# A change to a kernel

A Trainium2 kernel in raw Bass. Each change is traced through the code before it is run; then its result is given, and at the end why.

## The inputs

From the reference program:

~~~python
D_MODEL = 1024
BATCH = 1
SEQ = 2048
DEPTH = 1
CTX_LEN = 256
GRID_W = 64
D_INNER = 2 * D_MODEL
W_POOL = D_INNER // 2
W_SSD = D_INNER - W_POOL
POOL_WINDOWS = (2, 4, 8, 16)
N_POOL_GROUPS = len(POOL_WINDOWS)
POOL_GROUP_W = W_POOL // N_POOL_GROUPS
SSD_HEADDIM = 64
SSD_HEADS = W_SSD // SSD_HEADDIM
SSD_GROUPS = 4
SSD_HEADS_PER_GROUP = SSD_HEADS // SSD_GROUPS
D_STATE = 128
D_CONV = 4
CONV_LEFT = D_CONV // 2
CHUNK = 128
N_DIR = 2
GN = SSD_GROUPS * D_STATE
CONV_DIM = W_SSD + 2 * GN
OFF_POOL_Z = W_POOL
OFF_SSD_Z = 2 * W_POOL
OFF_XBC = 2 * W_POOL + W_SSD
OFF_DT = OFF_XBC + CONV_DIM
PROJ_DIM = OFF_DT + N_DIR * SSD_HEADS
EPS = 1e-6
_first_inputs = first_inputs
_narrow_inputs = first_inputs
CHUNK_2 = 64
D_MIX = D_MODEL
D_LRU = D_MIX // 2
D_ATTN = D_MIX - D_LRU
HEAD_DIM = 64
N_ATTN_HEADS = D_ATTN // HEAD_DIM
LRU_BLOCKS = 8
LRU_BLOCK_W = D_LRU // LRU_BLOCKS
CONV_W = 4
LRU_C = 8.0
Q_BLOCK = 128
N_IN = 2 * D_LRU + 4 * D_ATTN + N_ATTN_HEADS
def setup_inputs(seed=0):
    out = dict(first_inputs(seed))
    for name, value in second_inputs(seed + 1).items():
        if name != "x":
            out[name + "_2"] = value
    return out
def setup_inputs(seed=0):
    import zlib
    import numpy as np
    out = dict(_drawn_inputs(seed))
    spreads = {}
    factors = {'conv_b': 8.0, 'd_skip': 8.0, 'ssd_norm_w': 2.71, 'b_gate_a_2': 3.339}
    for name, (base, spread) in spreads.items():
        noise = np.random.default_rng([zlib.crc32(name.encode()), seed]).standard_normal(out[name].shape)
        drawn = base * np.exp(spread * noise) if base else spread * noise
        out[name] = __import__('jax').numpy.asarray(drawn.astype(out[name].dtype))
    for name, factor in factors.items():
        out[name] = (out[name] * factor).astype(out[name].dtype)
    return out
~~~

## The kernel

This version passes the check below. Parts that the changes do not touch are left out, as marked.

~~~python
from contextlib import ExitStack, contextmanager
import numpy as np
import concourse.bass as bass
from concourse import mybir
ALU = mybir.AluOpType
ACT = mybir.ActivationFunctionType
AX_X = mybir.AxisListType.X
F32 = mybir.dt.float32
F32R = mybir.dt.float32r
P = 128
D = 1024
KT = D // P
SEQ, CTX = 2048, 256
TOK = SEQ + CTX
LT, CT = SEQ // P, CTX // P
TT = LT + CT
CH = 512
NCH = SEQ // CH
EPS = 1e-6
W_HALF = 1024
HEADS, GROUPS, HPG, HD, NS = 16, 4, 4, 64, 128
NDH = 2 * HEADS
WINDOWS = (2, 4, 8, 16)
GRID_R, GRID_C = 32, 64
# ... lines 25 to 35 left out
        self.sem, self.base, self.local = sem, 0, 0
# ... lines 37 to 45 left out
        before = self.base + self.local
# ... lines 47 to 52 left out
class Kit:
    def __init__(self, nc):
        self.nc, self.in_use = nc, []
    def sbuf(self, ctx, name, shape, dt=F32):
        return ctx.enter_context(self.nc.sbuf_tensor(name, shape, dt))
    def psum(self, ctx, name, shape):
        return ctx.enter_context(self.nc.psum_tensor(name, shape, F32))
    def sem(self, name):
        self.in_use.append(self.nc.alloc_semaphore(name))
        return self.in_use[-1]
# ... lines 63 to 72 left out
        sb = lambda *args: kit.sbuf(ctx, *args)
# ... lines 74 to 322 left out
        self.turned, self.stored, self.func, self.scale, self.width = turned, stored, func, scale, width
# ... lines 324 to 327 left out
    def num(self, back=0):
        b = self.b0 - back
        return b if self.i is None else b + 2 * self.i
    def at(self, table, d=0):
        first = table[self.b0 + d]
        if self.i is None:
            return first
        rate = table[self.b0 + d + 2] - first
        for k in range(self.turns):
            assert table[self.b0 + d + 2 * k] == first + rate * k, (self.b0, d, k)
        return first + rate * self.i
RAW_W = 2 + SEQ + 3 + CTX + 1
CTX_AT = SEQ + 3
def project(nc, kit, a, s, name, kinds, plan, xT, w_dram, conv, has_ctx):
# ... lines 342 to 359 left out
    with ExitStack() as ctx:
        sb = lambda *args: kit.sbuf(ctx, *args)
# ... lines 362 to 389 left out
        def walk(eng, body, per=None):
# ... lines 391 to 403 left out
        with nc.Block() as block:
# ... lines 405 to 434 left out
                def body(w):
                    load_w(w, 2)
                    if kind_of[w.b0].how == "pool" and (w.b0 - kind_of[w.b0].first) % 2 == 0:
                        wait(sp, pool_ok, w.at(T_pool))
                        grp = (w.num() - kind_of[w.b0].first)
                        g0 = (w.b0 - kind_of[w.b0].first) // 2
                        g = g0 if w.i is None else g0 + w.i
                        if g0 == 0:
                            wait(sp, tok_out, 16 * T_tok[w.b0])
                        sp.dma_start(inv, a["inv_count"][g:g + 1, :].partition_broadcast(P) if isinstance(g, int)
                                     else a["inv_count"][bass.ds(g, 1), :].partition_broadcast(P)).then_inc(inv_in, 16)
                    if w.b0 >= 1:
                        stores(Where(w.b0 - 1, w.i, w.turns))
# ... lines 448 to 456 left out
            def _(act):
# ... lines 458 to 470 left out
                def body(w):
# ... lines 472 to 475 left out
                    for c in range(kd.chunks):
                        act.wait_ge(ch_ok, w.at(T_ch) + c + 1)
                        cols, width = chunk_cols(c)
# ... lines 479 to 495 left out
                        if kd.how == "conv":
                            at = conv.left + c * CH if c < NCH else conv.left + CTX_AT
# ... lines 498 to 500 left out
                        else:
                            at = c * CH if c < NCH else CTX_AT
                            act.activation(direct[n][:, at:at + width], src, kd.func,
                                           scale=kd.scale).then_inc(ev_ok, 1)
# ... lines 505 to 511 left out
            def _(v):
# ... lines 513 to 528 left out
                def step(ins):
                    dve.mark(ins)
                    v.wait_ge(dve.sem, dve.value)
                def conv_block(w):
# ... lines 533 to 535 left out
                    bias = conv.tab[:, bass.ds(conv.b_at + m, 1)] if w.i is not None \
# ... lines 537 to 547 left out
                def pool_block(w):
# ... lines 549 to 567 left out
                    rows = spans(box, u, GRID_R, lambda x, i, j: x[:, i:j, :])
# ... lines 569 to 573 left out
                def body(w):
                    kd = kind_of[w.b0]
                    low(w, 1)
                    if w.b0 >= 1:
                        read_groups(Where(w.b0 - 1, w.i, w.turns))
                    if kd.how == "conv":
                        conv_block(w)
                    if kd.how == "pool":
                        pool_block(w)
# ... lines 583 to 600 left out
            def _(pe):
                def turn(w, groups):
                    kd, n = kind_of[w.b0], w.b0 % 2
                    src = act_b if kd.how == "conv" else direct[n]
                    for g in groups:
                        if g == groups[0]:
                            if kd.how == "conv":
                                pe.wait_ge(silu_ok, w.at(T_conv, 1))
                            else:
                                pe.wait_ge(ev_ok, w.at(T_ch, 1))
                        wait(pe, te_ok, w.at(T_gr) + max(0, g - 2))
# ... lines 612 to 614 left out
                def body(w):
# ... lines 616 to 618 left out
                    for c in range(kd.chunks):
                        cols, width = chunk_cols(c)
                        if before is not None:
                            pe.wait_ge(ev_ok, w.at(T_ch, -1) + min(c, before.chunks - 1) + 1)
# ... lines 623 to 656 left out
def softplus(v, step, exp, out, x, t):
# ... lines 658 to 666 left out
    step(v.scalar_tensor_tensor(t[2], t[2], 1.0, t[0], ALU.add, ALU.mult))
    step(v.tensor_scalar(t[0], x, 0.0, None, ALU.max))
    step(v.scalar_tensor_tensor(out, t[2], 2.0, t[0], ALU.mult, ALU.add))
def ssd_decays(nc, kit, a, s, r):
    F = TT * NDH
    with ExitStack() as ctx:
        sb = lambda *args: kit.sbuf(ctx, *args)
        bias, alog = sb("dt_bias_row", [P, NDH]), sb("a_log_row", [P, NDH])
        xr, adt, tot = sb("dt_raw", [P, TT, NDH]), sb("adt", [P, TT, NDH]), sb("acum_end", [P, TT, NDH])
# ... lines 676 to 681 stand in the diff
        psE = kit.psum(ctx, "psE", [P, 2, 512])
        k = kit
# ... lines 684 to 690 stand in the diff
            def _(sp):
                for dst, src in ((bias[:], a["dt_bias"].partition_broadcast(P)), (alog[:], a["a_log"].partition_broadcast(P)),
                                 (xr[:], a["dt_tok"].rearrange("(t p) c -> p t c", p=P)),
                                 (sel[0][:], a["sel_last"]), (sel[1][:], a["sel_first"]),
# ... lines 695 to 705 stand in the diff
                act.activation(alog[:], alog[:], ACT.Exp).then_inc(e_done, 1)
                act.wait_ge(ek_ok, 1)
                act.activation(t[0][:], t[0][:], ACT.Exp).then_inc(e_done, 1)
                act.wait_ge(ac_ok, 4)
                act.activation(r.eac[:], r.acum[:], ACT.Exp).then_inc(e_done, 1)
                act.wait_ge(ek_ok, 2)
                act.activation(r.wst[:], t[0][:], ACT.Exp).then_inc(e_done, 1)
                act.activation(r.cdec[:], tot[:], ACT.Exp).then_inc(e_done, 1)
            @block.vector
            def _(v):
                def step(ins):
                    dve.mark(ins)
                    v.wait_ge(dve.sem, dve.value)
# ... lines 719 to 721 left out
                v.wait_ge(ld, 128)
# ... lines 723 to 735 left out
                v.tensor_tensor_scan(sums[:, 0, :], keepm[0][:], rows[:, 0, :], 0.0, ALU.mult, ALU.add).then_inc(scan_ok, 1)
                v.tensor_tensor_scan(sums[:, 1, ::-1], keepm[1][:, ::-1], rows[:, 1, ::-1], 0.0, ALU.mult,
                                     ALU.add).then_inc(scan_ok, 1)
                for d in range(2):
                    v.wait_ge(back_ok, d + 1)
                    v.tensor_copy(r.acum[:, :, d * HEADS:(d + 1) * HEADS],
                                  psB[:, d, 0:TT * HEADS].rearrange("p (t h) -> p t h", h=HEADS)).then_inc(ac_ok, 1)
                for d in range(2):
# ... lines 744 to 749 stand in the diff
                v.wait_ge(e_done, 4)
                v.tensor_tensor(r.wst[:], r.wst[:], r.dt[:], ALU.mult)
            @block.tensor
            def _(pe):
                pe.wait_ge(adt_ok, 1)
                for d in range(2):
                    for g in range(5):
                        q = 5 * d + g
# ... lines 758 to 762 left out
                for d in range(2):
                    pe.wait_ge(scan_ok, d + 1)
# ... lines 765 to 768 left out
                for d in range(2):
                    pe.wait_ge(ac_ok, d + 1)
                    pe.matmul(psE[:, d, 0:TT * HEADS].rearrange("p (t h) -> p t h", h=HEADS), sel[d][:],
                              r.acum[:, :, d * HEADS:(d + 1) * HEADS], start=True, stop=True).then_inc(end_ok, 1)
def heads_of(row):
    return row.unsqueeze(2).to_broadcast([P, HEADS, HD])
def by_head(t):
    return t.rearrange("p (h d) -> p h d", d=HD)
def ssd_states(nc, kit, a, s, r):
    STEPS = 19
    with ExitStack() as ctx:
        sb = lambda *args: kit.sbuf(ctx, *args)
        xs = [sb(f"st_xs{n}", [P, W_HALF]) for n in range(2)]
        bt = [sb(f"st_b{n}", [P, GROUPS * NS]) for n in range(2)]
        xw = [sb(f"st_xw{n}", [P, W_HALF]) for n in range(2)]
        mid = sb("st_mid", [P, W_HALF])
        psS = [kit.psum(ctx, f"psS{n}", [P, W_HALF]) for n in range(2)]
        k = kit
        ld = [k.sem(f"st_loaded{n}") for n in range(2)]
        zero_ok, xw_ok, s_ok, h_ok = (k.sem(f"st_{n}") for n in ("zeroed", "weighted", "summed", "state_ready"))
# ... lines 789 to 797 left out
        def walk(eng, body, count=0, tally=None):
# ... lines 799 to 810 left out
        with nc.Block() as block:
            @block.sync
            def _(sp):
                def load(j, n):
                    c = chunk(j)
                    if not isinstance(j, int) or j >= 2:
                        sp.wait_ge(s_ok, j - 1)
                    sp.dma_start(xs[n][:], tok(a["xs_tok"], c)).then_inc(ld[n], 16)
                    sp.dma_start(bt[n][:], tok(a["b_tok"], c)).then_inc(ld[n], 16)
# ... lines 820 to 827 left out
            def _(g):
                def body(j, half, n):
                    d = 0 if isinstance(j, int) and j >= 17 else 1
                    c = chunk(j)
                    weight = heads_of(one(r.wst, c)[:, d * HEADS:(d + 1) * HEADS])
                    g.wait_ge(ld[n], 32 * (half + 1))
                    if not isinstance(j, int) or j >= 2:
                        g.wait_ge(s_ok, j - 1)
                    g.tensor_tensor(by_head(xw[n][:]), by_head(xs[n][:]), weight, ALU.mult).then_inc(xw_ok, 1)
                walk(g, body)
            @block.tensor
            def _(pe):
                def body(j, half, n):
                    pe.wait_ge(xw_ok, j + 1)
                    if not isinstance(j, int) or j >= 2:
                        pe.wait_ge(h_ok, j - 1)
                    for grp in range(GROUPS):
                        mm = pe.matmul(psS[n][:, grp * 256:(grp + 1) * 256], bt[n][:, grp * NS:(grp + 1) * NS],
                                       xw[n][:, grp * 256:(grp + 1) * 256], start=True, stop=True)
                    mm.then_inc(s_ok, 1)
                walk(pe, body)
            @block.vector
            def _(v):
                v.memset(r.hb[:, 17, :], 0.0).then_inc(zero_ok, 1)
                v.memset(r.hf[0][:], 0.0).then_inc(zero_ok, 1)
                v.wait_ge(zero_ok, 2)
                def body(j, half, n):
                    c = chunk(j)
                    if isinstance(j, int) and j >= 17:
                        src, dst, d = r.hf[j - 17][:], r.hf[18 - j][:], 0
                    else:
                        src, dst, d = r.hb[:, c, :], r.hb[:, c - 1, :], 1
                    decay = heads_of(one(r.cdec, c)[:, d * HEADS:(d + 1) * HEADS])
                    v.wait_ge(s_ok, j + 1)
                    dve.mark(v.tensor_tensor(by_head(mid[:]), by_head(src), decay, ALU.mult))
                    v.wait_ge(dve.sem, dve.value)
                    v.tensor_tensor(dst, mid[:], psS[n][:], ALU.add).then_inc(h_ok, 1)
                    v.wait_ge(h_ok, j + 1)
                walk(v, body, 1, dve)
def ssd_outputs(nc, kit, a, s, r):
# ... lines 868 to 892 stand in the diff
            return t[c * P:(c + 1) * P, :] if isinstance(c, int) else t[bass.ds(c * P, P), :]
        def cols(t, c):
            t = t.rearrange("g n l -> n g l")
            return t[:, :, c * P:(c + 1) * P] if isinstance(c, int) else t[:, :, bass.ds(c * P, P)]
        def part(t, c, d):
            return t[:, c, d * HEADS:(d + 1) * HEADS]
# ... lines 899 to 1013 stand in the diff
                    pe.wait_ge(S["xw_ok"], c + 1)
                    if not first:
# ... lines 1016 to 1029 stand in the diff
                        pe.wait_ge(S["g_ok"], c)
                    offset(n, r.hf[n]).then_inc(S["off_f_ok"], 1)
                    pe.wait_ge(S["m_ok"], 2 * c + 2)
                    pe.wait_ge(S["xd_ok"], 3 * c + 3)
                    for q in range(2):
# ... lines 1035 to 1048 stand in the diff
                    early(2 * i + 2, i + 1, 0)
# ... lines 1050 to 1056 stand in the diff
        r = Names()
        r.dt, r.acum, r.eac, r.wst, r.cdec = (sb("ssd_" + n, [P, TT, NDH]) for n in ("dt", "acum", "eac", "wst", "cdec"))
        r.dskip = sb("ssd_dskip", [P, HEADS])
        ssd_decays(nc, kit, a, s, r)
        r.hb = sb("ssd_hb", [P, LT + 2, W_HALF])
        r.hf = [sb(f"ssd_hf{n}", [P, W_HALF]) for n in range(2)]
        ssd_states(nc, kit, a, s, r)
        ssd_outputs(nc, kit, a, s, r)
def walk_tiles(eng, body, tally=None, per=0):
# ... lines 1066 to 1084 left out
def mix_out(nc, kit, a, s):
    MT = 2 * KT
    with ExitStack() as ctx:
        sb = lambda *args: kit.sbuf(ctx, *args)
# ... lines 1089 to 1106 left out
        S = k.sems("m_", ("rows_in", "scaled", "w_hi_ok", "w_lo_ok", "ssq", "root4", "gs", "yp", "hi_p", "hi_g", "lo_p", "lo_g",
                  "pool", "turn_g", "turn_h", "half", "r", "sq", "root", "x1", "mv", "root2", "hn", "ev_a", "ev_v",
                  "d_in", "zp_in", "g_in", "x_in", "x1_out", "h2_out", "sum_ok"))
        p_in = [k.sem(f"m_piece_loaded{n}") for n in range(4)]
        dve = Tally(k.sem("m_dve_chain"))
        with nc.Block() as block:
            @block.sync
            def _(sp):
# ... lines 1115 to 1122 left out
                def load(t):
# ... lines 1124 to 1131 left out
                    sp.dma_start(g[:], rows_at(a["g_tok"], t)).then_inc(S["g_in"], 16)
# ... lines 1133 to 1135 left out
                def body(t, n):
                    if not ends(t) and not (isinstance(t, int) and t == LT - 2):
                        load(t + 2)
                    sp.wait_ge(S["x1"], t + 1)
                    if not ends(t):
                        sp.dma_start(xt[:], rows_at(a["x"], t + 1)).then_inc(S["x_in"], 16)
                    sp.dma_start(rows_at(a["x1"], t), rt[:]).then_inc(S["x1_out"], 16)
# ... lines 1143 to 1158 left out
            def _(act):
                for q in range(MT):
                    v_at = V_PSCALE + q if q < KT else V_SNORM + q - KT
                    act.wait_ge(S["scaled"], q + 1)
                    act.activation(w_hi[:, q, :], piece[q % 4][:], ACT.Copy,
                                   scale=s.cols1[:, v_at:v_at + 1]).then_inc(S["w_hi_ok"], 1)
                def squares(t):
# ... lines 1166 to 1173 left out
                    act.activation(st4[:, 1, :], st4[:, 0, :], ACT.Sqrt, scale=1.0 / 256,
                                   bias=s.eps[:, 0:1]).then_inc(S["root4"], 1)
# ... lines 1176 to 1182 left out
                def evacuate(t):
# ... lines 1184 to 1186 left out
                    for q in range(KT // 2):
                        ins = act.activation(tiles(h2t)[:, q, :], psH[:, q, :], ACT.Identity,
                                             scale=s.mod2[:, 1, q:q + 1], bias=s.mod2[:, 0, q:q + 1])
                    ins.then_inc(S["ev_a"], 1)
                def body(t, n):
                    if not ends(t):
                        squares(t + 1)
                        highs(t + 1, 1 - n)
                    if not starts(t):
                        evacuate(t - 1)
                    act.wait_ge(S["r"], 2 * (t + 1))
                    for q in range(2):
                        ins = act.activation(hn[:, q * CH:(q + 1) * CH], rt[:, q * CH:(q + 1) * CH], ACT.Square,
                                             accum_out=st1[:, q:q + 1])
                        ins.then_inc(S["sq"], 1)
                    act.wait_ge(S["sum_ok"], t + 1)
                    act.activation(st1[:, 3:4], st1[:, 2:3], ACT.Sqrt, scale=1.0 / D, bias=s.eps[:, 0:1]).then_inc(S["root"], 1)
                    act.wait_ge(S["mv"], t + 1)
                    act.activation(st1[:, 5:6], mv[:, 1:2], ACT.Sqrt, bias=s.eps[:, 1:2]).then_inc(S["root2"], 1)
# ... lines 1206 to 1211 left out
                def step(ins):
                    dve.mark(ins)
                    v.wait_ge(dve.sem, dve.value)
# ... lines 1215 to 1289 left out
            def _(pe):
                def front(t, n):
# ... lines 1292 to 1323 left out
                def body(t, n):
                    half(t, n, 0)
                    if not ends(t):
                        front(t + 1, 1 - n)
                    if not starts(t):
                        turned_norm(t - 1)
                    half(t, n, 1)
# ... lines 1331 to 1335 left out
def split_h2(nc, kit, a, hT):
    hi, lo = hT
    with ExitStack() as ctx:
        h = [kit.sbuf(ctx, f"h2_raw{n}", [P, SEQ]) for n in range(2)]
        ld = [kit.sem(f"h2_loaded{n}") for n in range(2)]
# ... lines 1341 to 1373 left out
def lru(nc, kit, a, s):
    NT = W2 // P
    with ExitStack() as ctx:
        sb = lambda *args: kit.sbuf(ctx, *args)
        xc, rr, ii, rt, zr = (sb(f"l_{n}", [P, NT, SEQ]) for n in ("xc", "gate_a", "gate_x", "root", "zr"))
        inv = [sb(f"l_inv{n}", [P, SEQ]) for n in range(2)]
        dec = [sb(f"l_decay{n}", [P, SEQ]) for n in range(2)]
# ... lines 1381 to 1383 left out
        ones = sb("l_ones", [P, 2])
# ... lines 1385 to 1388 left out
        S = k.sems("l_", ("w_zero", "w_in", "gate", "sig", "ask", "exp", "halfc", "tanh", "root", "ix", "u", "h",
                          "sq", "hz", "out", "sum", "rms"))
        x_in, z_in = [k.sem(f"l_x_loaded{n}") for n in range(NT)], k.sem("l_z_loaded")
# ... lines 1392 to 1455 left out
                def step(ins):
                    dve.mark(ins)
                    v.wait_ge(dve.sem, dve.value)
# ... lines 1459 to 1483 left out
        sb = lambda *args: kit.sbuf(ctx, *args)
# ... lines 1485 to 1487 left out
        rows, one, sums = sb("f_rows", [NH2, SEQ]), sb("f_ones", [NH2, SEQ]), sb("f_sums", [NH2, SEQ])
        whole = sb("f_scaled", [NH2, SEQ])
        parts = [sb(f"f_part{n}", [NH2, SEQ], F32R) for n in range(2)]
        S = kit.sems("f_", ("fl_in", "ask", "exp", "soft", "soft_out", "rows_in", "sums", "out"))
# ... lines 1492 to 1511 left out
                def step(ins):
                    dve.mark(ins)
                    v.wait_ge(dve.sem, dve.value)
# ... lines 1515 to 1525 left out
                v.tensor_copy(parts[0][:], whole[:]).then_inc(S["sums"], 1)
                v.wait_ge(S["sums"], 1)
                v.tensor_tensor(parts[1][:], whole[:], parts[0][:].bitcast(F32), ALU.subtract).then_inc(S["sums"], 1)
def attention(nc, kit, a, s, y):
    VD, QT = HD2 + 1, SEQ // P
# ... lines 1531 to 1539 left out
    with ExitStack() as ctx:
        sb = lambda *args: kit.sbuf(ctx, *args)
        rk, rq = sb("t_k_raw", [P, SEQ]), sb("t_q_raw", [P, SEQ])
        KA, QA = ([sb(f"t_{m}{n}", [P, SEQ], F32R) for n in range(2)] for m in ("KA", "QA"))
        KB, QB = ([sb(f"t_{m}{n}", [KB_ROWS, SEQ], F32R) for n in range(2)] for m in ("KB", "QB"))
# ... lines 1545 to 1548 left out
        causal, full = sb("t_causal", [P, 2, P]), sb("t_full", [P, P])
        ident_r, mask_q, mask_k = sb("t_ident", [P, P], F32R), sb("t_mask_q", [P, P], F32R), sb("t_mask_k", [P, 2 * P], F32R)
# ... lines 1551 to 1553 left out
        psS = [kit.psum(ctx, f"t_psS{n}", [P, 2, CH]) for n in range(2)]
        psO = kit.psum(ctx, "t_psO", [VD, CH])
        psX = kit.psum(ctx, "t_psX", [P, CH])
        turned_y = psX[:, 0:4 * VD].rearrange("p (t d) -> p t d", d=VD)
        S = kit.sems("t_", ("tables_in", "ready", "raw_in", "act_split", "dve_split", "first", "first_read", "max",
                            "x_turned", "x_read", "logits", "prob", "pv", "out_read", "spare"))
        row_in = [kit.sem(f"t_rows_loaded{n}") for n in range(2)]
# ... lines 1561 to 1569 left out
        with nc.Block() as block:
# ... lines 1571 to 1589 left out
                def rows(h, n):
                    g.dma_start(KM[n][HD2:HD2 + 2, :], a["forget"][h]).then_inc(row_in[n], 16)
                    g.dma_start(KB[n][HD2:HD2 + 2, :], a["forget"][h]).then_inc(row_in[n], 16)
                    g.dma_start(va[n][:, :, 0:HD2], heads_v[h]).then_inc(row_in[n], 16)
# ... lines 1594 to 1716 left out
            def _(v):
                def step(ins):
                    dve.mark(ins)
                    v.wait_ge(dve.sem, dve.value)
                def split(h, n, k):
                    cols = slice(k % 2 * (SEQ // 2), (k % 2 + 1) * (SEQ // 2))
# ... lines 1723 to 1787 left out
                v.tensor_copy(mask_k[:, 0:P], full[:]).then_inc(S["ready"], 1)
# ... lines 1789 to 1800 left out
def out2(nc, kit, a, s, y):
    NT = W2 // P
    with ExitStack() as ctx:
        sb = lambda *args: kit.sbuf(ctx, *args)
        w_hi, w_lo = sb("o_w_hi", [P, 2 * NT, D], F32R), sb("o_w_lo", [P, 2 * NT, D], F32R)
        gate, gain, bias = (sb(f"o_{n}", [P, D]) for n in ("gate", "gain", "bias"))
# ... lines 1807 to 1816 left out
        bn, mv, st = sb("o_bn", [P, 2, 6]), sb("o_mv", [P, 2]), sb("o_st", [P, 2])
        psA, psR = (kit.psum(ctx, f"o_ps{n}", [P, 2, CH]) for n in "AR")
        psG = [kit.psum(ctx, f"o_psG{n}", [P, NT, P]) for n in range(2)]
        S = kit.sems("o_", ("rows_in", "scaled", "w_hi", "w_lo", "za_in", "za", "sq", "root", "ya", "turn", "hi_r",
                            "hi_a", "lo_r", "lo_a", "prod", "res", "mv", "root2", "norm", "y"))
# ... lines 1822 to 1824 left out
        half = LT // 2
        def walk(eng, body, tally=None, per=0):
# ... lines 1827 to 1838 left out
        def late(t):
            return not isinstance(t, int) or t >= 2
        with nc.Block() as block:
# ... lines 1842 to 1855 left out
                def body(t, i, n):
                    sp.wait_ge(S["y"], t + 1)
                    sp.dma_start(rows_at(a["out"], t), x[n][:]).then_inc(out[n], 16)
                    if not isinstance(t, int) or t < LT - 2:
                        sp.wait_ge(out[n], 16 * (i + 1))
                        load(t + 2, n)
# ... lines 1862 to 1867 left out
                def body(t, i, n):
                    g.wait_ge(S["norm"], t + 1)
                    g.tensor_tensor(x[n][:], x[n][:], bias[:], ALU.add).then_inc(S["y"], 1)
# ... lines 1871 to 1873 left out
            def _(act):
                for q in range(2 * NT):
                    v_at = V2_NLRU + q
                    act.wait_ge(S["scaled"], q + 1)
                    act.activation(w_hi[:, q, :], piece[q % 2][:], ACT.Copy,
                                   scale=s.cols2[:, v_at:v_at + 1]).then_inc(S["w_hi"], 1)
# ... lines 1880 to 1894 left out
                def body(t, i, n):
                    if not ends(t):
                        highs(t + 1, i + n, 1 - n)
                    act.wait_ge(S["mv"], t + 1)
                    act.activation(st[:, 0:1], mv[:, 1:2], ACT.Sqrt, bias=s.eps[:, 1:2]).then_inc(S["root2"], 1)
# ... lines 1900 to 1903 left out
                def step(ins):
                    dve.mark(ins)
                    v.wait_ge(dve.sem, dve.value)
# ... lines 1907 to 1968 left out
                def body(t, i, n):
                    if not ends(t):
                        turn(t + 1, 1 - n)
                    pe.wait_ge(S["lo_r"], t + 1)
                    pe.wait_ge(S["lo_a"], t + 1)
                    if not starts(t):
                        pe.wait_ge(S["res"], t)
                    for m, acc in enumerate((psR, psA)):
                        for h in range(2):
                            for q in range(m * NT, (m + 1) * NT):
                                for j, (yy, w) in enumerate(((yh, w_hi), (yh, w_lo), (yl, w_hi))):
                                    mm = pe.matmul(acc[:, h, :], yy[n][:, q, :], w[:, q, h * CH:(h + 1) * CH],
                                                   start=(q == m * NT and j == 0), stop=(q == (m + 1) * NT - 1 and j == 2))
                        mm.then_inc(S["prod"], 1)
# ... lines 1983 to 1985 left out
def packed(inputs):
    i = {k: np.asarray(v) for k, v in inputs.items()}
    tiles = lambda v: np.ascontiguousarray(v.reshape(-1, P).T)
    def rows(w):
        return w.reshape(-1, P, w.shape[1]).transpose(1, 0, 2)
# ... lines 1991 to 2010 left out
    upper = (r[:, None] <= r[None, :]).astype(f)
    return {
        "x": i["x"][0], "ctx": i["ctx"][0], "cols1": cols1, "cols2": cols2, "ident": np.eye(P, dtype=f),
        "c3": np.ascontiguousarray(c3.reshape(KT, P, 3).transpose(1, 0, 2)),
        "wada": blocks(wada, 256), "gate_bias": np.concatenate([i["b_ada"][0, 2 * D:], i["b_ada_2"][0, 2 * D:]]).reshape(8, 256),
        "w_in": blocks(w_in, P), "w_in_2": blocks(w_in_2, P), "inv_count": inv,
        "sel_last": np.outer(r == P - 1, np.ones(P)).astype(f), "sel_first": np.outer(r == 0, np.ones(P)).astype(f),
        "keep_fwd": np.tile((np.arange(TOK) % P != 0).astype(f), (HEADS, 1)),
# ... lines 2019 to 2024 stand in the diff
        "pool_w": np.ascontiguousarray(i["pool_w"][0].reshape(4, 2, P, 256).transpose(2, 0, 1, 3)),
        "w_out": np.ascontiguousarray(rows(i["w_out"][0])), "final_norm": i["final_norm_w"].reshape(1, D),
        "b_fgate": np.repeat(i["b_fgate_2"][0], P // NH2).reshape(P, 1),
        "w_gate_a": i["w_gate_a_2"][0], "w_gate_x": i["w_gate_x_2"][0],
        "w_out_2": np.ascontiguousarray(rows(i["w_out_2"][0])),
        "ln_gain": i["ln_gain_2"][0].reshape(1, D), "ln_bias": i["ln_bias_2"][0].reshape(1, D),
    }
# ... lines 2032 to 2038 stand in the diff
def tables(nc, kit, a, s):
    ok = kit.sem("tables_loaded")
    with nc.Block() as block:
        @block.sync
        def _(sp):
            for dst, src in ((s.cols1, a["cols1"]), (s.cols2, a["cols2"]), (s.ident, a["ident"])):
                sp.dma_start(dst[:], src).then_inc(ok, 16)
            sp.wait_ge(ok, 48)
# ... lines 2047 to 2051 left out
    kit, s = Kit(nc), Names()
    with ExitStack() as keep:
        s.cols1, s.cols2 = kit.sbuf(keep, "cols1", [P, P]), kit.sbuf(keep, "cols2", [P, 64])
        s.ident = kit.sbuf(keep, "ident", [P, P])
# ... lines 2056 to 2087 left out
~~~

## The check

Each version is built for the chip and then run in the instruction-level simulator with its race detector on. The run must end, and the outputs must be finite and agree with the reference within bounds. A version can fail by a data race, a semaphore race, a deadlock, NaN or inf, wrong values, a read of memory that it has not written, or a refusal by the build. The simulator fills memory that was never written with NaN and refuses most reads of bytes that still belong to an earlier tile. The race detector takes semaphore waits and drains, with what follows from them, as order. Queue order serves between TensorE's matmuls and transposes, except in the row-tile case below; on another engine it does not order a compute instruction's write after an earlier compute instruction's read, whatever the distance. It also counts as data races, when nothing orders them, two engines on one PSUM bank and 32-partition quadrant, reads included; two matmuls from different row tiles of one tiling mode into one bank and quadrant; and two Pool instructions in which different Q7 cores both read or both write the same 16 partitions, the cores being counted from each operand's start partition. A wait on an engine's compute instruction covers its earlier compute instructions. Most reads of SBUF or PSUM bytes last written under another tensor's name are refused, padding included.

## Change 1, to the kernel above

~~~diff
--- before.py
+++ after.py
@@ -676,6 +676,7 @@
         t = [sb(f"sp_tmp{n}", [P, TT, NDH]) for n in range(3)]
         sel = [sb(f"sel_{n}", [P, P]) for n in ("last", "first")]
         rows, sums = sb("adt_rows", [HEADS, 2, TOK]), sb("acum_rows_sb", [HEADS, 2, TOK])
+        parts = [sb(f"acum_part{n}", [HEADS, 2, TOK], F32R) for n in range(2)]
         keepm = [sb(f"chunk_keep{n}", [HEADS, TOK]) for n in range(2)]
         psA = [kit.psum(ctx, f"psA{n}", [HEADS, 4, P]) for n in range(2)]
         psB = kit.psum(ctx, "psB", [P, 2, 512])
@@ -684,7 +685,7 @@
         ld, ek_ok, e_done = k.sem("d_loaded"), k.sem("d_exp_asked"), k.sem("d_exp_done")
         adt_ok, tr_ok, rd_ok = k.sem("d_adt_ready"), k.sem("d_rows_turned"), k.sem("d_rows_read")
         scan_ok, back_ok, ac_ok, end_ok = (k.sem(n) for n in ("d_scanned", "d_sums_turned", "d_acum_ready", "d_ends_ready"))
-        st = k.sem("d_rows_stored")
+        st, part_ok = k.sem("d_rows_stored"), k.sem("d_part_ready")
         dve = Tally(k.sem("d_dve_chain"))
         with nc.Block() as block:
             @block.sync
@@ -695,11 +696,12 @@
                                  (keepm[0][:], a["keep_fwd"]), (keepm[1][:], a["keep_bwd"]),
                                  (r.dskip[:], a["d_skip"].partition_broadcast(P))):
                     sp.dma_start(dst, src).then_inc(ld, 16)
-                sp.wait_ge(scan_ok, 2)
-                for d in range(2):
-                    sp.dma_start(a["acum_rows"][:, d * HEADS:(d + 1) * HEADS, :].rearrange("t h l -> h t l"),
-                                 sums[:, d].rearrange("h (t l) -> h t l", l=P)).then_inc(st, 16)
-                sp.wait_ge(st, 32)
+                for m in range(2):
+                    sp.wait_ge(part_ok, m + 1)
+                    for d in range(2):
+                        sp.dma_start(a["acum_rows"][m, :, d * HEADS:(d + 1) * HEADS, :].rearrange("t h l -> h t l"),
+                                     parts[m][:, d].rearrange("h (t l) -> h t l", l=P).bitcast(F32)).then_inc(st, 16)
+                sp.wait_ge(st, 64)
             @block.scalar
             def _(act):
                 act.wait_ge(ld, 128)
@@ -744,6 +746,10 @@
                     v.wait_ge(end_ok, d + 1)
                     v.tensor_copy(tot[:, :, d * HEADS:(d + 1) * HEADS],
                                   psE[:, d, 0:TT * HEADS].rearrange("p (t h) -> p t h", h=HEADS)).then_inc(ac_ok, 1)
+                v.wait_ge(scan_ok, 2)
+                v.tensor_copy(parts[0][:], sums[:]).then_inc(part_ok, 1)
+                v.wait_ge(part_ok, 1)
+                v.tensor_tensor(parts[1][:], sums[:], parts[0][:].bitcast(F32), ALU.subtract).then_inc(part_ok, 1)
                 v.wait_ge(ac_ok, 4)
                 step(v.tensor_tensor(t[0][:], tot[:], r.acum[:], ALU.subtract))
                 v.nop().then_inc(ek_ok, 1)
@@ -868,25 +874,27 @@
     with ExitStack() as ctx:
         sb = lambda *args: kit.sbuf(ctx, *args)
         two = lambda name, shape: [sb(f"{name}{n}", shape) for n in range(2)]
-        rowb, xs, bt, zt = two("y_decay", [P, NDH, P]), two("y_xs", [P, W_HALF]), two("y_b", [P, 512]), two("y_z", [P, W_HALF])
+        dec, xs, bt, zt = two("y_decay", [P, NDH, P]), two("y_xs", [P, W_HALF]), two("y_b", [P, 512]), sb("y_z", [P, W_HALF])
+        seg_r, seg_l = sb("y_seg_r", [10, NDH * P], F32R), sb("y_seg_l", [10, 8, P], F32R)
         bT, cT = two("y_bT", [P, GROUPS, P]), two("y_cT", [P, GROUPS, P])
         xd = two("y_xd", [P, 2, W_HALF])
-        xw, xk = two("y_xw", [P, W_HALF]), sb("y_xskip", [P, W_HALF])
-        cbm = two("y_cb", [P, 2, GROUPS, P])
-        y, t2 = two("y_out", [P, W_HALF]), sb("y_t2", [P, W_HALF])
-        mid = sb("y_mid", [P, W_HALF])
-        tri = sb("y_masks", [P, 2, P])
+        xw, xk = sb("y_xw", [P, W_HALF]), sb("y_xskip", [P, W_HALF])
+        cb = two("y_cb", [P, GROUPS, P])
+        y, tmp = sb("y_out", [P, W_HALF]), sb("y_tmp", [P, W_HALF])
+        tri, tri_r = sb("y_masks", [P, 2, P]), sb("y_masks_r", [P, 2, P], F32R)
+        ident_r = sb("y_ident", [P, P], F32R)
         psCB = kit.psum(ctx, "psCB", [P, GROUPS, P])
+        psE = kit.psum(ctx, "psSeg", [P, 4, P])
         psS = kit.psum(ctx, "psSt", [P, W_HALF])
         psY = kit.psum(ctx, "psY", [P, W_HALF])
         psO = kit.psum(ctx, "psO", [P, W_HALF])
         k = kit
-        names = ("xw_ok", "xd_ok", "cb_ok", "cbm_ok", "s_ok", "h_ok", "segf_ok", "expf_ok", "expb_ok", "m_ok",
-                 "off_f_ok", "off_b_ok", "t1_ok", "t2_ok", "yd_ok", "g_ok", "relu_ok")
+        names = ("xw_ok", "xd_ok", "cb_ok", "cbm_ok", "s_ok", "h_ok", "seg_ok", "exp_ok", "m_ok", "ready",
+                 "off_f_ok", "off_b_ok", "t1_ok", "t2_ok", "yd_ok", "g_ok")
         S = k.sems("y_", names)
         ld = [k.sem(f"y_loaded{n}") for n in range(2)]
-        st = [k.sem(f"y_stored{n}") for n in range(2)]
-        mk_in = k.sem("y_masks_loaded")
+        st, z_in = k.sem("y_stored"), k.sem("y_z_loaded")
+        mk_in, const_in, row_in = k.sem("y_masks_loaded"), k.sem("y_seg_constants_loaded"), k.sem("y_seg_rows_loaded")
         dve = Tally(k.sem("y_dve_chain"))
         NC = LT
         def tokens(t, c):
@@ -899,115 +907,133 @@
         with nc.Block() as block:
             @block.sync
             def _(sp):
-                sp.dma_start(tri[:, 0], a["upper"]).then_inc(mk_in, 16)
-                sp.dma_start(tri[:, 1], a["lower"]).then_inc(mk_in, 16)
+                sp.dma_start(tri[:, 0], a["causal_turned"]).then_inc(mk_in, 16)
+                sp.dma_start(tri[:, 1], a["causal"]).then_inc(mk_in, 16)
                 def load(c, n):
-                    row = a["acum_rows"][c:c + 1] if isinstance(c, int) else a["acum_rows"][bass.ds(c, 1)]
-                    sp.dma_start(rowb[n][:].rearrange("p h l -> p (h l)"),
-                                 row.rearrange("o h l -> o (h l)").partition_broadcast(P)).then_inc(ld[n], 16)
                     for dst, src in ((xs[n][:], tokens(a["xs_tok"], c)), (bt[n][:], tokens(a["b_tok"], c)),
-                                     (zt[n][:], tokens(a["z_tok"], c)), (bT[n][:], cols(a["bT"], c)), (cT[n][:], cols(a["cT"], c))):
+                                     (bT[n][:], cols(a["bT"], c)), (cT[n][:], cols(a["cT"], c))):
                         sp.dma_start(dst, src).then_inc(ld[n], 16)
-                def store(c, n):
+                def store(c, n, last=False):
                     sp.wait_ge(S["g_ok"], c + 1)
-                    sp.dma_start(tokens(a["g_tok"], c), y[n][:]).then_inc(st[n], 16)
+                    sp.dma_start(tokens(a["g_tok"], c), y[:]).then_inc(st, 16)
+                    if not last:
+                        sp.dma_start(zt[:], tokens(a["z_tok"], c + 1)).then_inc(z_in, 16)
                 load(0, 0)
+                sp.dma_start(zt[:], tokens(a["z_tok"], 0)).then_inc(z_in, 16)
                 load(1, 1)
                 with sp.Fori(0, NC // 2 - 1) as i:
                     for n in range(2):
                         store(2 * i + n, n)
                         load(2 * i + n + 2, n)
                 for n in range(2):
-                    store(NC - 2 + n, n)
-                for n in range(2):
-                    sp.wait_ge(st[n], 16 * NC // 2)
+                    store(NC - 2 + n, n, n == 1)
+                sp.wait_ge(st, 16 * NC)
             @block.gpsimd
             def _(g):
-                with g.Fori(0, NC // 2) as i:
+                def rows(c):
+                    at = (lambda m: a["acum_rows"][m, c]) if isinstance(c, int) else \
+                        (lambda m: a["acum_rows"][m, bass.ds(c, 1)].rearrange("o h l -> (o h) l"))
+                    for m in range(2):
+                        g.dma_start(seg_r[m:m + 1, :].rearrange("o (h l) -> o h l", l=P),
+                                    at(m).rearrange("(o h) l -> o h l", o=1)).then_inc(row_in, 16)
+                        g.dma_start(seg_l[2 + 4 * m:6 + 4 * m], at(m).rearrange("(q j) l -> j q l", j=4)).then_inc(row_in, 16)
+                def body(c, half, n, last):
+                    g.wait_ge(ld[n], 80 * (half + 1))
+                    if not isinstance(c, int) or c > 0:
+                        g.wait_ge(S["s_ok"], c)
+                    g.tensor_tensor(by_head(xw[:]), by_head(xs[n][:]), heads_of(part(r.wst, c, 0)),
+                                    ALU.mult).then_inc(S["xw_ok"], 1)
+                    for d in range(2):
+                        g.tensor_tensor(by_head(xd[n][:, d, :]), by_head(xs[n][:]), heads_of(part(r.dt, c, d)),
+                                        ALU.mult).then_inc(S["xd_ok"], 1)
+                    if not isinstance(c, int) or c > 0:
+                        g.wait_ge(S["t1_ok"], c)
+                    g.tensor_tensor(by_head(xk[:]), by_head(xs[n][:]), heads_of(r.dskip[:]),
+                                    ALU.mult).then_inc(S["xd_ok"], 1)
+                    if not last:
+                        rows(c + 1)
+                g.dma_start(seg_r[:], a["seg_r"]).then_inc(const_in, 16)
+                g.dma_start(seg_l[:], a["seg_l"]).then_inc(const_in, 16)
+                g.wait_ge(const_in, 32)
+                rows(0)
+                g.wait_ge(S["exp_ok"], 1)
+                for n in range(2):
+                    body(n, 0, n, False)
+                with g.Fori(1, NC // 2 - 1) as i:
                     for n in range(2):
-                        c = 2 * i + n
-                        g.wait_ge(ld[n], 96 * (i + 1))
-                        g.tensor_tensor(by_head(xw[n][:]), by_head(xs[n][:]), heads_of(part(r.wst, c, 0)),
-                                        ALU.mult).then_inc(S["xw_ok"], 1)
-                        for d in range(2):
-                            g.tensor_tensor(by_head(xd[n][:, d, :]), by_head(xs[n][:]), heads_of(part(r.dt, c, d)),
-                                            ALU.mult).then_inc(S["xd_ok"], 1)
-                        g.wait_ge(S["t1_ok"], c)
-                        g.tensor_tensor(by_head(xk[:]), by_head(xs[n][:]), heads_of(r.dskip[:]),
-                                        ALU.mult).then_inc(S["xd_ok"], 1)
+                        body(2 * i + n, i, n, False)
+                for n in range(2):
+                    body(NC - 2 + n, NC // 2 - 1, n, n == 1)
             @block.scalar
             def _(act):
-                with act.Fori(0, NC // 2) as i:
+                def body(c, half, n):
+                    for q in range(8):
+                        act.wait_ge(S["seg_ok"], 8 * c + q + 1)
+                        if q == 0 and (not isinstance(c, int) or c > 1):
+                            act.wait_ge(S["yd_ok"], c - 1)
+                        act.activation(dec[n][:, 4 * q:4 * q + 4, :], psE[:], ACT.Exp).then_inc(S["exp_ok"], 1)
+                for n in range(2):
+                    body(n, 0, n)
+                with act.Fori(1, NC // 2) as i:
                     for n in range(2):
-                        c = 2 * i + n
-                        act.wait_ge(ld[n], 96 * (i + 1))
-                        for h in range(HEADS, NDH):
-                            ins = act.activation(rowb[n][:, h, :], rowb[n][:, h, :], ACT.Relu, scale=-1.0,
-                                                 bias=r.acum[:, c, h:h + 1])
-                        ins.then_inc(S["relu_ok"], 1)
-                        act.wait_ge(S["relu_ok"], c + 1)
-                        act.activation(rowb[n][:, HEADS:NDH, :], rowb[n][:, HEADS:NDH, :], ACT.Exp,
-                                       scale=-1.0).then_inc(S["expb_ok"], 1)
-                        act.wait_ge(S["segf_ok"], c + 1)
-                        act.activation(rowb[n][:, 0:HEADS, :], rowb[n][:, 0:HEADS, :], ACT.Exp).then_inc(S["expf_ok"], 1)
+                        body(2 * i + n, i, n)
             @block.vector
             def _(v):
                 def step(ins):
                     dve.mark(ins)
                     v.wait_ge(dve.sem, dve.value)
                 def front(c, half, n):
-                    v.wait_ge(ld[n], 96 * (half + 1))
-                    for h in range(HEADS):
-                        ins = v.tensor_scalar(rowb[n][:, h, :], rowb[n][:, h, :], r.acum[:, c, h:h + 1], 0.0,
-                                              ALU.subtract, ALU.min)
-                    ins.then_inc(S["segf_ok"], 1)
                     v.wait_ge(S["cb_ok"], c + 1)
-                    for d in range(2):
-                        ins = v.tensor_tensor(cbm[n][:, d], psCB[:], tri[:, d].unsqueeze(1).to_broadcast([P, GROUPS, P]),
-                                              ALU.mult)
-                        ins.then_inc(S["cbm_ok"], 1)
+                    v.tensor_copy(cb[n][:], psCB[:]).then_inc(S["cbm_ok"], 1)
                     if not isinstance(c, int) or c > 0:
                         v.wait_ge(S["h_ok"], c)
-                    step(v.tensor_tensor(by_head(mid[:]), by_head(r.hf[n][:]), heads_of(part(r.cdec, c, 0)), ALU.mult))
+                    step(v.tensor_tensor(by_head(tmp[:]), by_head(r.hf[n][:]), heads_of(part(r.cdec, c, 0)), ALU.mult))
                     v.wait_ge(S["s_ok"], c + 1)
                     if not isinstance(c, int) or c > 0:
                         v.wait_ge(S["off_f_ok"], c)
-                    v.tensor_tensor(r.hf[1 - n][:], mid[:], psS[:], ALU.add).then_inc(S["h_ok"], 1)
-                    for d, e in enumerate((S["expf_ok"], S["expb_ok"])):
-                        v.wait_ge(e, c + 1)
-                        v.wait_ge(S["cbm_ok"], 2 * c + d + 1)
-                        m = rowb[n][:, d * HEADS:(d + 1) * HEADS, :].rearrange("p (g q) l -> p g q l", g=GROUPS)
-                        v.tensor_tensor(m, m, cbm[n][:, d].unsqueeze(2).to_broadcast([P, GROUPS, HPG, P]),
+                    v.tensor_tensor(r.hf[1 - n][:], tmp[:], psS[:], ALU.add).then_inc(S["h_ok"], 1)
+                def products(c, n):
+                    v.wait_ge(S["cbm_ok"], c + 1)
+                    for d in range(2):
+                        v.wait_ge(S["exp_ok"], 8 * c + 4 * d + 4)
+                        m = dec[n][:, d * HEADS:(d + 1) * HEADS, :].rearrange("p (g q) l -> p g q l", g=GROUPS)
+                        v.tensor_tensor(m, m, cb[n][:].unsqueeze(2).to_broadcast([P, GROUPS, HPG, P]),
                                         ALU.mult).then_inc(S["m_ok"], 1)
                 def back(c, half, n):
                     v.wait_ge(S["off_f_ok"], c + 1)
-                    if not isinstance(half, int) or half > 0:
-                        v.wait_ge(st[n], 16 * half)
-                    step(v.tensor_tensor(by_head(y[n][:]), by_head(psO[:]), heads_of(part(r.eac, c, 0)), ALU.mult))
+                    if not isinstance(c, int) or c > 0:
+                        v.wait_ge(st, 16 * c)
+                    step(v.tensor_tensor(by_head(y[:]), by_head(psO[:]), heads_of(part(r.eac, c, 0)), ALU.mult))
                     v.wait_ge(S["yd_ok"], c + 1)
-                    v.tensor_tensor(y[n][:], y[n][:], psY[:], ALU.add).then_inc(S["t1_ok"], 1)
+                    v.tensor_tensor(y[:], y[:], psY[:], ALU.add).then_inc(S["t1_ok"], 1)
                     v.wait_ge(S["off_b_ok"], c + 1)
-                    step(v.tensor_tensor(by_head(t2[:]), by_head(psO[:]), heads_of(part(r.eac, c, 1)), ALU.mult))
-                    step(v.tensor_tensor(y[n][:], y[n][:], t2[:], ALU.add))
-                    v.tensor_tensor(y[n][:], y[n][:], zt[n][:], ALU.mult).then_inc(S["g_ok"], 1)
+                    v.wait_ge(S["h_ok"], c + 1)
+                    step(v.tensor_tensor(by_head(tmp[:]), by_head(psO[:]), heads_of(part(r.eac, c, 1)), ALU.mult))
+                    step(v.tensor_tensor(y[:], y[:], tmp[:], ALU.add))
+                    v.wait_ge(z_in, 16 * (c + 1))
+                    v.tensor_tensor(y[:], y[:], zt[:], ALU.mult).then_inc(S["g_ok"], 1)
                 v.wait_ge(mk_in, 32)
+                v.tensor_copy(tri_r[:], tri[:]).then_inc(S["ready"], 1)
+                v.tensor_copy(ident_r[:], s.ident[:]).then_inc(S["ready"], 1)
                 front(0, 0, 0)
+                products(0, 0)
                 front(1, 0, 1)
                 back(0, 0, 0)
+                products(1, 1)
                 with v.Fori(1, NC // 2) as i:
                     with dve.turn(i - 1, 8, NC // 2 - 1):
-                        front(2 * i, i, 0)
-                        back(2 * i - 1, i - 1, 1)
-                        front(2 * i + 1, i, 1)
-                        back(2 * i, i, 0)
+                        for n in range(2):
+                            front(2 * i + n, i, n)
+                            back(2 * i + n - 1, i, 1 - n)
+                            products(2 * i + n, n)
                 back(NC - 1, NC // 2 - 1, 1)
             @block.tensor
             def _(pe):
                 def early(c, half, n):
-                    pe.wait_ge(ld[n], 96 * (half + 1))
+                    pe.wait_ge(ld[n], 80 * (half + 1))
                     first = isinstance(c, int) and c == 0
                     if not first:
-                        pe.wait_ge(S["cbm_ok"], 2 * c)
+                        pe.wait_ge(S["cbm_ok"], c)
                     for g in range(GROUPS):
                         mm = pe.matmul(psCB[:, g, :], bT[n][:, g, :], cT[n][:, g, :], start=True, stop=True)
                     mm.then_inc(S["cb_ok"], 1)
@@ -1016,14 +1042,23 @@
                         pe.wait_ge(S["h_ok"], c)
                     for g in range(GROUPS):
                         mm = pe.matmul(psS[:, g * 256:(g + 1) * 256], bt[n][:, g * NS:(g + 1) * NS],
-                                       xw[n][:, g * 256:(g + 1) * 256], start=True, stop=True)
+                                       xw[:, g * 256:(g + 1) * 256], start=True, stop=True)
                     mm.then_inc(S["s_ok"], 1)
                 def offset(c, state):
                     for g in range(GROUPS):
                         mm = pe.matmul(psO[:, g * 256:(g + 1) * 256], cT[c][:, g, :], state[:, g * 256:(g + 1) * 256],
                                        start=True, stop=True)
                     return mm
-                def late(c, n):
+                def exponents(c, q):
+                    if q == 0:
+                        pe.wait_ge(row_in, 64 * (c + 1))
+                    if not isinstance(c, int) or c > 0 or q > 0:
+                        pe.wait_ge(S["exp_ok"], 8 * c + q)
+                    out = psE[:].rearrange("p h l -> p (h l)")
+                    pe.matmul(out, seg_l[:, q, :], seg_r[:, q * CH:(q + 1) * CH], start=True, stop=False)
+                    pe.matmul(psE[:], ident_r[:], tri_r[:, q // 4].unsqueeze(1).to_broadcast([P, 4, P]), start=False,
+                              stop=True).then_inc(S["seg_ok"], 1)
+                def late(c, n, last=False):
                     first = isinstance(c, int) and c == 0
                     if not first:
                         pe.wait_ge(S["h_ok"], c)
@@ -1035,14 +1070,19 @@
                         pe.matmul(psY[:, q * CH:(q + 1) * CH], s.ident[:], xk[:, q * CH:(q + 1) * CH],
                                   start=True, stop=False, skip_group_check=True)
                         for h in range(8 * q, 8 * q + 8):
+                            if not last and h % 2 == 0:
+                                exponents(c + 1, h // 2)
                             for d in range(2):
-                                mm = pe.matmul(psY[:, h * HD:(h + 1) * HD], rowb[n][:, d * HEADS + h, :],
+                                mm = pe.matmul(psY[:, h * HD:(h + 1) * HD], dec[n][:, d * HEADS + h, :],
                                                xd[n][:, d, h * HD:(h + 1) * HD], start=False,
                                                stop=(h == 8 * q + 7 and d == 1), skip_group_check=True)
                     mm.then_inc(S["yd_ok"], 1)
                     pe.wait_ge(S["t1_ok"], c + 1)
                     offset(n, r.hb[:, c, :]).then_inc(S["off_b_ok"], 1)
+                pe.wait_ge(S["ready"], 2)
                 early(0, 0, 0)
+                for q in range(8):
+                    exponents(0, q)
                 with pe.Fori(0, NC // 2 - 1) as i:
                     early(2 * i + 1, i, 1)
                     late(2 * i, 0)
@@ -1050,7 +1090,7 @@
                     late(2 * i + 1, 1)
                 early(NC - 1, NC // 2 - 1, 1)
                 late(NC - 2, 0)
-                late(NC - 1, 1)
+                late(NC - 1, 1, True)
 def ssd(nc, kit, a, s):
     with ExitStack() as ctx:
         sb = lambda *args: kit.sbuf(ctx, *args)
@@ -2019,6 +2059,9 @@
         "keep_bwd": np.tile((np.arange(TOK) % P != P - 1).astype(f), (HEADS, 1)),
         "upper": upper, "lower": np.ascontiguousarray(upper.T),
         "causal": ((upper.T - 1) * 1e30).astype(f),
+        "seg_r": np.concatenate([np.zeros((2, NDH * P)),
+                                 np.tile(-1.0 * (np.arange(NDH * P) // P % 4 == np.arange(4)[:, None]), (2, 1))]).astype(f),
+        "seg_l": np.ones((10, 8, P), f),
         "causal_turned": np.ascontiguousarray(((upper - 1) * 1e30).astype(f)),
         "dt_bias": i["dt_bias"][0].reshape(1, NDH), "a_log": i["a_log"][0].reshape(1, NDH),
         "d_skip": i["d_skip"][0].reshape(1, HEADS),
@@ -2032,7 +2075,7 @@
 SCRATCH = {"gate_rows": [P, 2 * D],
            "xs_tok": [TOK, W_HALF], "b_tok": [TOK, GROUPS * NS], "z_tok": [SEQ, W_HALF], "dt_tok": [TOK, NDH],
            "bT": [4, P, SEQ], "cT": [4, P, SEQ], "zpT": [8, P, SEQ], "dT": [8, P, SEQ],
-           "acum_rows": [TT, NDH, P], "g_tok": [SEQ, W_HALF],
+           "acum_rows": [2, TT, NDH, P], "g_tok": [SEQ, W_HALF],
            "x1": [SEQ, D], "h2T": [KT, P, SEQ],
            "xcT": [4, P, SEQ], "zrT": [4, P, SEQ], "qkT": [8, P, SEQ], "va_tok": [SEQ, 2 * W2], "flT": [1, NH2, SEQ],
            "softf": [P, P], "forget": [NH2, 2, SEQ], "hzT": [4, P, SEQ]}
~~~

### Trace

1. Hunks in order.
 - `ssd_decays`: adds `parts` (F32R, two of [16, 2, 2304]) and semaphore `part_ok`. SP stores both parts to a doubled `acum_rows`, and `st` now reaches 64.
 - DVE there: two added writes of `parts`.
 - `ssd_outputs` buffers: `dec` replaces `rowb`; `seg_r`, `seg_l`, `tri_r`, `ident_r` and PSUM `psE` are new; `xw`, `y`, `zt` become single; `cb` replaces `cbm`; `tmp` merges `t2` and `mid`.
 - SP: `ld` gets five loads (80); `zt` moves to `z_in`; one `st`.
 - Pool: loads constants, `rows(c)` and a peeled loop, with a wait on `exp_ok`.
 - Act: eight exponentials per chunk from `psE`.
 - DVE: `front`, `products`, `back`.
 - PE: `exponents(c, q)` interleaved in `late`, plus a prologue.
 - Host: `seg_r`, `seg_l`, scratch shape.

2. `parts`. DVE waits `scan_ok` 2, writes `parts[0]` with `part_ok` 1, waits for it, then writes `parts[1]`. SP stores part m after `part_ok` m+1: two parts times two directions times 16 gives 64, as `sp.wait_ge(st, 64)` asks. The `bitcast(F32)` keeps the SP copy from casting, which the Trainium skill's DMA page allows only from GpSimd. This stage closes.

3. PSUM in `ssd_outputs`: psCB 1 bank, psE 1, psS 2, psY 2, psO 2, so 8 of 8.

4. SBUF bytes per partition.
 - New block: dec 32768, xs 8192, bt 4096, zt 4096, seg_r 16384, seg_l 4096, bT and cT 8192, xd 16384, xw and xk 8192, cb 4096, y and tmp 8192, masks 2048, ident_r 512. The sum is 117248.
 - The five tables take 11520, dskip 64, hb 73728, hf 8192: 93504.
 - With cols1, cols2 and ident (1280) the total is 212032, against about 212,800 (about 208 KiB).
 - The few small tensors in omitted lines decide the remaining bytes, about 800; the total cannot be formed fully. A small risk stays.

5. Algebra. Rows 0 and 1 of `seg_r` hold the acum parts, with ones in `seg_l`. Rows 2..9 are -1 for head mod 4 == j, against acum in `seg_l` from `(q j) l -> j q l`. Each output is acum[h,l] - acum[h,l'], and `ident_r` adds 0 or -1e30. `causal_turned` keeps l' <= l, and `causal` keeps l' >= l. Both match the removed masks. The F32 to F32R loads come from Pool, where a cast is allowed.

6. Start of the block, engine by engine.
 - PE: `pe.wait_ge(S["ready"], 2)`, then `early(0, 0, 0)`, then `for q in range(8): exponents(0, q)`.
 - Inside `early(0,0,0)`: `ld[0]` >= 80; `cbm_ok` skipped as first; four psCB matmuls, `cb_ok` 1. Then comes the unconditional `pe.wait_ge(S["xw_ok"], c + 1)`, which is `xw_ok` >= 1.
 - Pool: two constant loads, `const_in` 32, `rows(0)`, then `g.wait_ge(S["exp_ok"], 1)`. Only after that does `body(0, 0, 0, False)` run, whose first tensor_tensor increments `xw_ok`.
 - Act: `act.wait_ge(S["seg_ok"], 8 * c + q + 1)`, which is `seg_ok` >= 1, before the first increment of `exp_ok`.

7. Question: is there another source for any of the three? `xw_ok` is incremented only by the xw multiply in Pool's `body`. `exp_ok` is incremented only by Act's activation. `seg_ok` is incremented only by the second matmul in `exponents`, and the earliest of these in PE order is `exponents(0, 0)`, behind `early(0)`. PE waits for Pool, Pool for Act, Act for PE. All counters stand at 0.

8. Could the PE wait be passed by queue overlap? The semaphore wait stands in the PE stream ahead of the exponent matmuls. The tensor-engine page limits reordering to LDWEIGHTS pulled ahead; MATMULs start in program order. `exponents(0, 0)` cannot complete first. The cycle holds on every schedule.

9. The other engines at that point: DVE does `tri_r`, `ident_r`, the `cb[0]` copy and the `tmp` product, then waits on `s_ok` 1. SP has issued its loads and waits on `g_ok` 1. Neither can release PE.

10. Question: does anything race before the stop? Constants precede `rows(0)` through `const_in`. `row_in` 64 is reached by `rows(0)` alone. DVE's `tmp` and `cb[0]` writes are first uses, ordered by `cb_ok`. Nothing found.

11. Beyond the stop, `rows(1)` would be issued after only `exp_ok` 1, while `exponents(0, 1..7)` still read `seg_r` and `seg_l`; `body(0)` has no `s_ok` or `t1_ok` wait. That would be a data race, yet this version never issues `rows(1)`. For c = 1, `t1_ok` 1 follows `yd_ok` 1, and the matmul raising that comes after `exponents(1, 7)`, so `rows(2)` is ordered.

12. Remaining places, middle trip c = 6.
 - `xw` waits `s_ok` 6, after the matmuls of chunk 5 read it.
 - `dec[0]` waits `yd_ok` 5, after `late(4)`.
 - `cb[0]` waits `cb_ok` 7, issued by PE after `late(4)` waited `m_ok` 10.
 - `y` waits `st` 96, and `zt` waits `z_in` 112, each with one transfer in flight.
 - `tmp` in `back` waits `h_ok` c+1, and the waited step on `y` before it covers the read of `tmp` in `front(c + 1)`.
 - `dve.turn(..., 8, ...)` matches two fronts of one step and two backs of three.
 - Last trip: `late(15, 1, True)` skips exponents, Pool skips `rows(16)`, `st` ends at 256.

13. Weighing. The prologue cycle of step 7 is certain and met first. The `rows(1)` race of step 11 is never reached, and the tight SBUF sum of step 4 is only a possibility. The forecast is that the run stops with PE on `xw_ok`, Pool on `exp_ok` and Act on `seg_ok`.

Verdict before the run: it deadlocks (chance of passing: 3 in 100).

### Result

The version deadlocked.

~~~text
DeadlockException: Deadlock detected!
simulate(): machine quiescent with 54 timeline(s) still parked — deadlock:
  core 0 I-15915: parked on SemWait { wait: SyncWait { sync_type: semaphore, id: 135, ant_name: Some("y_g_ok"), wait_mode: sem_ge_reg, wait_value: None, wait_reg: Some("SP_tmp_6497") }, receive_overhead_ns: 0 }
  core 0 I-6571: parked on SemWait { wait: SyncWait { sync_type: semaphore, id: 127, ant_name: Some("y_exp_ok"), wait_mode: sem_ge_imm, wait_value: Some(1), wait_reg: None }, receive_overhead_ns: 8 }
  core 0 I-6695: parked on SemWait { wait: SyncWait { sync_type: semaphore, id: 126, ant_name: Some("y_seg_ok"), wait_mode: sem_ge_imm, wait_value: Some(1), wait_reg: None }, receive_overhead_ns: 8 }
[cut]
~~~

## Trying a fix

Two faults park these engines. `load` now issues four transfers, `xs`, `bt`, `bT` and `cT`, so `ld[n]` gains 64 per chunk, but Pool and PE wait for `80 * (half + 1)`; step 1 of the trace miscounted five. PE therefore likely stands first on `ld[0]`; its line is cut. The printed lines show Act on `y_seg_ok` 1, an engine on `y_exp_ok` 1, which is Pool's added wait, and SP on `y_g_ok`. Behind that lies the cycle of steps 6 and 7: PE needs `xw_ok`, Pool `exp_ok`, Act `seg_ok`. The repair tried here makes both counts 64 and lets `body(0)` run first. `rows(1)` still overwrites what `exponents(0, 0..7)` read, so the wait belongs just before it, for `seg_ok` 8.

~~~diff
--- before.py
+++ after.py
@@ -939,5 +939,5 @@
                         g.dma_start(seg_l[2 + 4 * m:6 + 4 * m], at(m).rearrange("(q j) l -> j q l", j=4)).then_inc(row_in, 16)
                 def body(c, half, n, last):
-                    g.wait_ge(ld[n], 80 * (half + 1))
+                    g.wait_ge(ld[n], 64 * (half + 1))
                     if not isinstance(c, int) or c > 0:
                         g.wait_ge(S["s_ok"], c)
@@ -952,4 +952,6 @@
                                     ALU.mult).then_inc(S["xd_ok"], 1)
                     if not last:
+                        if isinstance(c, int) and c == 0:
+                            g.wait_ge(S["seg_ok"], 8)
                         rows(c + 1)
                 g.dma_start(seg_r[:], a["seg_r"]).then_inc(const_in, 16)
@@ -957,5 +959,4 @@
                 g.wait_ge(const_in, 32)
                 rows(0)
-                g.wait_ge(S["exp_ok"], 1)
                 for n in range(2):
                     body(n, 0, n, False)
@@ -1031,5 +1032,5 @@
             def _(pe):
                 def early(c, half, n):
-                    pe.wait_ge(ld[n], 80 * (half + 1))
+                    pe.wait_ge(ld[n], 64 * (half + 1))
                     first = isinstance(c, int) and c == 0
                     if not first:
~~~

`body(0)` now raises `xw_ok` and `xd_ok` before Pool waits, so PE passes `early(0)` and issues all eight exponents, and `seg_ok` 8 releases `rows(1)`. That wait also orders the next `row_in` increments after PE's wait for 64. Later `rows` calls follow `t1_ok`. Loads reach 64 times 8 per buffer. The risk is a race or a value error in the rest of the block, which never ran before; the retraced counts and reuses all close. Chance of passing: 84 in 100.

The patched version passed the check.

The run confirms the patched waits as a set; the patched version was not run on a chip. No run separated the load counts from the moved wait, nor showed PE's first stop, so neither part is proven needed alone. The patch cures the fault and keeps the whole change. It gives up some overlap: Pool starts `body(1)` only after chunk 0's exponent matmuls. Waiting for `exp_ok` 8 at the same place would also order `rows(1)`.

## Why change 1 failed

The deciding rule follows from the code: every wait needs enough increments that do not themselves depend on that wait having passed. Before the change, six copies per chunk matched the waits for 96, and Pool's multiplies waited for `ld` and `t1_ok`, neither of which depended on Act in the first chunk. Read from the code, either fault alone would stop the kernel, though no run tested one alone. A chip would hang too.

The trace in hindsight. Steps 6 and 7 found a real cycle, which the patched version removes, but the earlier block was missed.
- Step 1, "`ld` gets five loads (80)": four loads, 64.
- Step 6, "`cb_ok` 1": PE cannot pass `ld[0]` >= 80, so `cb_ok` stays 0.
- Step 9, "then waits on `s_ok` 1": DVE stops at `cb_ok` 1, before copying `cb[0]`.
- Step 13, "The prologue cycle of step 7 is certain and met first" and "PE on `xw_ok`": certain, but PE meets `ld[0]` first.

The result confirms the Pool, Act and SP waits. The `rows(1)` race of step 11 is kept out of the patched version by `g.wait_ge(S["seg_ok"], 8)`. Step 4's space doubt rested on left-out lines; the failing version reached simulation, so it fitted.

To carry over. When a change adds or removes copies in a loader, recount the `dma_start` calls against every wait on that semaphore. When it adds or moves a wait, follow that wait, across the engines, to increments that do not depend on it. A first cycle found does not excuse the constants of the waits before it.
